# A change to a kernel

A Trainium2 kernel in raw Bass. Each change is traced through the code before it is run; then its result is given, and at the end why.

## The inputs

From the reference program:

~~~python
D_MODEL = 1024
BATCH = 1
SEQ = 256
DEPTH = 2
PL_DIM = 256
N_EVEN = (DEPTH + 1) // 2
N_ODD = DEPTH // 2
CONV_A_WIDTH = D_MODEL
CONV_A_KERNEL = 3
GDN_HEADS = 8
GDN_HEAD_DIM = 128
GDN_WIDTH = GDN_HEADS * GDN_HEAD_DIM
GDN_CONV_KERNEL = 4
GDN_CHUNK = 64
HGRN_HEAD_DIM = 128
HGRN_WIDTH = 2 * D_MODEL
HGRN_HEADS = HGRN_WIDTH // HGRN_HEAD_DIM
HGRN_CHUNK = 32
EVEN_IN = 4 * CONV_A_WIDTH + 4 * GDN_WIDTH + 2 * GDN_HEADS
EVEN_MIX = CONV_A_WIDTH + GDN_WIDTH
ODD_IN = 4 * HGRN_WIDTH
ODD_MIX = HGRN_WIDTH
DEEPNORM_ALPHA = (2.0 * DEPTH) ** 0.25
DEEPNORM_BETA = (8.0 * DEPTH) ** -0.25
NORM_EPS = 1e-5
DEPTH_2 = 1
N_MIXERS = 3
RMS_EPS = 1e-6
BLOCK = 128
NEG = -1e30
SWA_HEAD_DIM = 64
SWA_HEADS = D_MODEL // SWA_HEAD_DIM
SWA_KV_HEADS = SWA_HEADS // 8
SWA_GROUP = SWA_HEADS // SWA_KV_HEADS
WINDOW = 128
SB_HEAD_DIM = 64
SB_HEADS = D_MODEL // SB_HEAD_DIM
RET_QK_DIM = 256
RET_HEADS = D_MODEL // RET_QK_DIM
RET_V_DIM = 2 * RET_QK_DIM
D_FF = 4 * D_MODEL
def setup_inputs(seed=0):
    out = dict(first_inputs(seed))
    for name, value in second_inputs(seed + 1).items():
        if name != "x":
            out[name + "_2"] = value
    return out
def setup_inputs(seed=0):
    import zlib
    import numpy as np
    out = dict(_drawn_inputs(seed))
    spreads = {}
    factors = {'gdn_norm_g': 8.0,
     'lower_bounds': 8.0,
     'hgrn_norm_g': 8.0,
     'attn_norm_2': 6.432,
     'mlp_norm_2': 9.416,
     'final_norm_2': 8.113,
     'swa_sinks_2': 8.0}
    for name, (base, spread) in spreads.items():
        noise = np.random.default_rng([zlib.crc32(name.encode()), seed]).standard_normal(out[name].shape)
        drawn = base * np.exp(spread * noise) if base else spread * noise
        out[name] = __import__('jax').numpy.asarray(drawn.astype(out[name].dtype))
    for name, factor in factors.items():
        out[name] = (out[name] * factor).astype(out[name].dtype)
    return out
~~~

## The kernel

This version passes the check below. Parts that the changes do not touch are left out, as marked.

~~~python
from contextlib import ExitStack
import concourse.bass as bass
from concourse import mybir
F32 = mybir.dt.float32
F32R = mybir.dt.float32r
I32 = mybir.dt.int32
ALU = mybir.AluOpType
ACT = mybir.ActivationFunctionType
AX_X = mybir.AxisListType.X
P = 128
T = 256
NT = T // P
D = 1024
KT = D // P
COLS = 512
RAWK = 4
SPLK = 2
NRAW = 6
# ... lines 19 to 23 left out
AD = 64
# ... lines 25 to 30 left out
C_ID, C_UPTO, C_AFTER, C_ONES = 0, P, 2 * P, 3 * P
# ... lines 32 to 39 left out
GD_PARTS = ("gd_k", "gd_q", "gd_v", "gd_z")
GD_COLUMNS = {"gd_q": 0, "gd_k": 1, "gd_v": 2, "gd_z": 3}
HG_PARTS = ("hg_f", "hg_q", "hg_v", "hg_z")
HG_COLUMNS = {"hg_q": 0, "hg_f": 1, "hg_v": 2, "hg_z": 3}
SKEW = 10
# ... lines 45 to 47 left out
FIRST_OUT = FIRST_YA + 4 * KT
GD_STEPS = FIRST_OUT + SKEW
def load_list():
    def chunks(name, first, n):
        return [(name, first + i, 0, half) for i in range(n) for half in range(2)]
    def out_projection(name):
        first = [(name, c, 0, half) for c in range(2) for half in range(2)]
        return first + [(name, c, 1, half) for half in range(2) for c in range(2)]
    out = [(name, pair, 0, 0) for pair in range(GH // 2) for name in GD_PARTS]
    out += chunks("hcbz", 0, KT) + out_projection("out_even")
# ... lines 58 to 64 left out
LOADS = load_list()
SPLITS = 2 * len(LOADS)
FIRST_SPLIT = {}
# ... lines 68 to 78 left out
GROUPS = [("x_t", 0), ("x_t", 1)] + [(name, p) for p in range(GH // 2) for name in ("gd_kq", "gd_vz")] + [("hcbz", j) for j in range(KT)]
# ... lines 80 to 103 left out
LG = 3 * P + 2
OUT = ("out_even", "out_odd")
def part_count(layer, first, second):
    return 4 * layer + 2 * first + second + 1
def build(nc, a, consts, out):
    with ExitStack() as ctx:
        def sem(name):
            return ctx.enter_context(nc.semaphore(name))
        def sb(name, shape, dt=F32, stack=ctx):
            return stack.enter_context(nc.sbuf_tensor(name, shape, dt))
        raw = sb("raw", [P, NRAW, SPLK * COLS])
        whi = sb("whi", [P, NSPL, SPLK * COLS], F32R)
        wlo = sb("wlo", [P, NSPL, SPLK * COLS], F32R)
# ... lines 117 to 120 left out
        xtok = sb("xtok", [P, NT, D])
        x_hi = sb("x_hi", [P, KT, T], F32R)
        x_lo = sb("x_lo", [P, KT, T], F32R)
        ya_hi = sb("ya_hi", [P, KT, T], F32R)
        ya_lo = sb("ya_lo", [P, KT, T], F32R)
# ... lines 126 to 133 left out
        ident = con[:, C_ID:C_ID + P]
        upto = con[:, C_UPTO:C_UPTO + P]
        after = con[:, C_AFTER:C_AFTER + P]
# ... lines 137 to 142 left out
        with ExitStack() as ph:
# ... lines 144 to 148 left out
            tail_w = sb("tail_w", [P, KT, 16], stack=ph)
            tail_hi = sb("tail_hi", [P, KT, 16], F32R, stack=ph)
            tail_lo = sb("tail_lo", [P, KT, 16], F32R, stack=ph)
# ... lines 152 to 178 left out
        zt = sb("zt", [P, NT, D])
        gb = sb("gb", [P, 2, D])
        eg = sb("eg", [P, 2, COLS])
# ... lines 182 to 188 left out
        with ExitStack() as ph:
            qa = sb("qa", [P, KT, T], stack=ph)
# ... lines 191 to 211 left out
        x_loaded = [sem("x_loaded0"), sem("x_loaded1")]
        consts_loaded = sem("consts_loaded")
        stacks_loaded = sem("stacks_loaded")
        tail_loaded = sem("tail_loaded")
# ... lines 216 to 254 left out
        ya_hi_done = sem("ya_hi_done")
        ya_ready = sem("ya_ready")
        gdn_gates = sem("gdn_gates")
        gdn_products = sem("gdn_products")
        gdn_vector = sem("gdn_vector")
        gdn_exp = sem("gdn_exp")
        gdn_squares = sem("gdn_squares")
        gdn_level = sem("gdn_level")
        gdn_both = sem("gdn_both")
        gdn_rstd = sem("gdn_rstd")
        gdn_hi = sem("gdn_hi")
        gdn_ready = sem("gdn_ready")
        r_done = sem("r_done")
        mean_done = sem("mean_done")
        rstd_done = sem("rstd_done")
        row_spread = sem("row_spread")
        out_half = sem("out_half")
        ln_mean = sem("ln_mean")
        ln_rstd = sem("ln_rstd")
        ln_done = sem("ln_done")
        ln_turned = sem("ln_turned")
        ln_hi = sem("ln_hi")
        ln_ready = sem("ln_ready")
        gate_half = sem("gate_half")
        x2_turned = sem("x2_turned")
        x2_gained = sem("x2_gained")
        x2_hi = sem("x2_hi")
        x2_ready = sem("x2_ready")
        gate_tanh = sem("gate_tanh")
        x2_done = sem("x2_done")
        lb_diff = sem("lb_diff")
        lb_exp = sem("lb_exp")
        lb_done = sem("lb_done")
        hg_act = sem("hg_act")
        hg_decay = sem("hg_decay")
        hg_q = sem("hg_q")
        hg_v = sem("hg_v")
        hg_z = sem("hg_z")
        hg_ranked = sem("hg_ranked")
        hg_moved = sem("hg_moved")
        hg_level_mm = sem("hg_level_mm")
        hg_picked = sem("hg_picked")
        hg_cross_mm = sem("hg_cross_mm")
        hg_cross = sem("hg_cross")
        hg_o = sem("hg_o")
        hg_sq = sem("hg_sq")
        hg_sum = sem("hg_sum")
        hg_rs = sem("hg_rs")
        hg_yg = sem("hg_yg")
        hg_y = sem("hg_y")
        hg_hi = sem("hg_hi")
        hg_ready = sem("hg_ready")
        att_in = sem("att_in")
        att_neg = sem("att_neg")
        att_exp = sem("att_exp")
        att_t = sem("att_t")
        att_pt = sem("att_pt")
        att_sink = sem("att_sink")
        o_half = sem("o_half")
        mlp_turned = sem("mlp_turned")
        mlp_gained = sem("mlp_gained")
        mlp_hi = sem("mlp_hi")
        mlp_ready = sem("mlp_ready")
        att_scale = sem("att_scale")
        att_root = sem("att_root")
        att_o = sem("att_o")
        att_hi = sem("att_hi")
        att_ready = sem("att_ready")
        relu_done = sem("relu_done")
        a_hi_done = sem("a_hi_done")
        a_ready = sem("a_ready")
        final_done = sem("final_done")
        vec_chain, act_chain = sem("vec_chain"), sem("act_chain")
        def pair_of(name, i):
# ... lines 329 to 334 stand in the diff
            def rows(w, n=SPLK):
                return w[k0:k0 + n * P, :].rearrange("(k p) c -> p k c", p=P)
            def wide(w):
# ... lines 338 to 346 stand in the diff
            if name == "pl":
                return a["w_pl"][i][part * P:(part + 1) * P, :].rearrange("(k p) c -> p k c", p=P)
            tensor, layer, col = {"out_even": ("w_out_even", 0, i), "out_odd": ("w_out_odd", 0, i), "gate": ("w_pl_gate", i // 2, i % 2),
                                  "q_att": ("swa_w_qkv_2", 0, i), "o_att": ("swa_w_o_2", 0, i),
                                  "up": ("mlp_w_up_2", 0, i), "down": ("mlp_w_down_2", 0, i)}[name]
            w = a[tensor][layer]
            return rows(w[:, col * COLS:(col + 1) * COLS])
        ready_at = []
        total = [0] * NRAW
        for u in range(SPLITS):
            total[u % NRAW] += 16 * {"kv_att": 6, "hcbz": 2}.get(LOADS[u // 2][0], 1)
            ready_at.append(total[u % NRAW])
        def score_block(t, head, b):
            return lg[:, t % 3, LG * head + (P + 1) * b:LG * head + (P + 1) * b + P]
        def ranked(p, n):
            if n == 3:
                return q0[:, p % 2, :].rearrange("p (m b c) -> p m b c", b=2, c=64)
            return hw[:, n % 2, :].rearrange("p (m c r) -> p m c r", c=4, r=4 ** n)[:, :, 0:2, :]
        block = ctx.enter_context(nc.Block())
        @block.sync
        def _(sp):
            def load_x(c):
                cols = slice(c * COLS, (c + 1) * COLS)
                for i in range(NT):
                    sp.dma_start(xtok[:, i, cols], a["x"][0, i * P:(i + 1) * P, cols]).then_inc(x_loaded[c], 16)
            load_x(0)
            for u in range(SPLITS):
                c, part, slot = LOADS[u // 2], u % 2, u % NRAW
                if u == 1:
                    load_x(1)
                if u == NRAW:
                    for row, name in ((CONV_A, "conv_a_w"), (LB, "lower_bounds"), (LNG, "ln_g"), (LNB, "ln_b"), (ATTN, "attn_norm_2"),
                                      (MLPN, "mlp_norm_2"), (GDNG, "gdn_norm_g"), (HGRNG, "hgrn_norm_g")):
                        src = a[name][0] if name == "conv_a_w" else a[name]
                        src = src.rearrange("k (t p) -> (k t) p", p=P)
                        sp.dma_start(GAF[row:row + src.shape[0], 1, 0:P], src).then_inc(stacks_loaded, 16)
                if u >= NRAW:
                    sp.wait_ge(lo_done, u - NRAW + 1)
                dst = raw[:, slot, :]
                if c[0] == "kv_att":
                    k0 = (c[3] * RAWK + part * SPLK) * P
                    w = a["swa_w_qkv_2"][0][k0:k0 + SPLK * P, AH * AD:AH * AD + 2 * P]
                    w = w.rearrange("(k p) c -> p k c", p=P)
                    d = dst.rearrange("p (k c) -> p k c", k=SPLK)
                    for j in range(4):
                        sp.dma_start(d[:, :, j * AD:(j + 1) * AD], w[:, :, (j // 2) * AD:(j // 2 + 1) * AD]).then_inc(raw_ready[slot], 16)
                    for r in range(2):
                        sp.dma_start(d[:, :, (2 + r) * P:(3 + r) * P], w[:, :, P:2 * P]).then_inc(raw_ready[slot], 16)
                elif c[0] == "hcbz":
                    d, w = dst.rearrange("p (k s c) -> p k s c", k=SPLK, s=4), weights(c, part)
                    for k in range(SPLK):
                        sp.dma_start(d[:, k], w[:, k]).then_inc(raw_ready[slot], 16)
                else:
                    w = weights(c, part)
                    sp.dma_start(dst.rearrange("p (k c) -> p k c", k=w.shape[1]), w).then_inc(raw_ready[slot], 16)
            for i in range(NT):
                sp.wait_ge(final_done, 2 * i + 1)
                sp.dma_start(out[0, i * P:(i + 1) * P, 0:COLS], zt[:, i, 0:COLS]).then_inc(stored, 16)
        @block.gpsimd
        def _(pool):
            def scales(t):
                pool.wait_ge(att_root, t + 1)
                for first, n in ((0, 2), (2, 1)):
                    o = bass.AP(lg, (t % 3) * 2 * LG + first * (P + 1), [[3 * 2 * LG, P], [LG, 2], [P + 1, n], [1, P]])
                    scale = rsum[:, t % 2, first:first + 2].unsqueeze(2).unsqueeze(3).broadcast_to([P, 2, n, P])
                    ins = pool.tensor_tensor(o, o, scale, ALU.mult)
                ins.then_inc(att_scale, 1)
            for u in range(SPLITS):
                pool.wait_ge(hi_done, u + 1)
                if u >= NSPL:
                    pool.wait_ge(split_used, u - NSPL + 1)
                slot, half = u % NSPL, SPLK * COLS // 2
                first = half if u < FIRST_SPLIT[("up", 0, 0)] else 0
                if first:
                    pool.tensor_tensor(wlo[:, slot, 0:half], unit_slot(u)[:, 0:half], whi[:, slot, 0:half].bitcast(F32), ALU.subtract)
                pool.tensor_tensor(wlo[:, slot, first:2 * half], unit_slot(u)[:, first:2 * half], whi[:, slot, first:2 * half].bitcast(F32),
                                   ALU.subtract).then_inc(lo_done, 1)
                beside = u - FIRST_SPLIT[("q_att", 1, 0)] - AHEAD
                for t in {1: (0,), 2: (1,), 3: (2, 3, 4), 4: (5, 6), 5: (7,)}.get(beside, ()):
                    scales(t)
        @block.tensor
        def _(pe):
            at = {"unit": 0}
            def group_start(name, i):
                if BEFORE[(name, i)] > 0:
                    pe.wait_ge(pair_free[PAIR[(name, i)]], BEFORE[(name, i)])
            def three(out_, lw, rw, start, stop, l_cols=None):
                (lh, ll), (rh, rl_) = lw, rw
                pe.matmul(out_, lh, rh, start=start, stop=False, skip_group_check=True)
                pe.matmul(out_, lh, rl_, start=False, stop=False, skip_group_check=True)
                return pe.matmul(out_, ll, rh, start=False, stop=stop, skip_group_check=True)
            def unit_ready(u=None):
                if u is None:
                    u = at["unit"]
                    at["unit"] += 1
                pe.wait_ge(lo_done, u + 1)
                slot = u % NSPL
                return (whi[:, slot, :].rearrange("p (k c) -> p k c", k=SPLK), wlo[:, slot, :].rearrange("p (k c) -> p k c", k=SPLK))
            def feature_unit(name, i, q, xh, xl, tiles=4):
                if q == 0:
                    group_start(name, i)
                wh, wl = unit_ready()
                bank = pair_of(name, i)
                for kk in range(SPLK):
                    k = q * SPLK + kk
                    for t in range(tiles):
                        cols = slice(t * P, (t + 1) * P)
                        last = three(bank[t // 2][:, (t % 2) * T:(t % 2 + 1) * T], (wh[:, kk, cols], wl[:, kk, cols]),
                                     (xh[:, k, :], xl[:, k, :]), start=(k == 0 and t % 2 == 0), stop=(k == KT - 1))
                return last
            def token_unit(name, i, q, xh, xl, start, stop):
                wh, wl = unit_ready()
                bank = pair_of(name, i)
                for kk in range(SPLK):
                    k = q * SPLK + kk
                    for t in range(NT):
                        tok = slice(t * P, (t + 1) * P)
                        last = three(bank[t][:, :], (xh[:, k, tok], xl[:, k, tok]), (wh[:, kk, :], wl[:, kk, :]),
                                     start=start and kk == 0, stop=stop and kk == SPLK - 1)
                return last
            def dense_feature(name, i, q, xh, xl):
                feature_unit(name, i, q, xh, xl).then_inc(split_used, 1)
            def transposes(name, first, src, source_ready, counts, halves=range(2)):
                for c in halves:
                    pe.wait_ge(source_ready, counts[c])
                    group_start(name, first + c)
                    bank = pair_of(name, first + c)
                    for b in range(2):
# ... lines 475 to 481 stand in the diff
                tok = slice(t * P, (t + 1) * P)
                for kk in range(SPLK):
                    k = q * SPLK + kk
                    last = three(bank[:, :], (xh[:, k, tok], xl[:, k, tok]), (wh[:, kk, :], wl[:, kk, :]),
                                 start=start and kk == 0, stop=stop and kk == SPLK - 1)
                return last
            def part_transposes(layer, c, t, signal):
                bank = pair_of(OUT[layer], c)[t]
                for j in range(4):
                    k = 4 * c + j
                    last = pe.transpose(bank[:, j * P:(j + 1) * P], xtok[:, t, k * P:(k + 1) * P], ident)
                last.then_inc(signal, 1)
            def ln_transposes(layer, t):
                for c in range(2):
                    pe.wait_ge(ln_done, part_count(layer, t, c))
                    part_transposes(layer, c, t, ln_turned)
            def x2_transposes(layer, c, t):
                pe.wait_ge(x2_done, part_count(layer, c, t))
                part_transposes(layer, c, t, x2_turned)
            def layer_tail(layer):
                first = at["unit"] - SKEW
                at["unit"] = FIRST_SPLIT[("gate", 2 * layer, 0)] + 8
                for t in range(NT):
                    for n in range(SKEW, 16):
                        c, q = n // 2 % 2, n % 2 + 2 * (n // 4 % 2)
                        if t == 0:
                            pe.wait_ge((gdn_ready, hg_ready)[layer], (0, 4)[layer] + q + 1)
                        last = token_half(first + n, pair_of(OUT[layer], c)[t], t, q, yb_hi, yb_lo, False, q == 3)
                        if t == 1:
                            last.then_inc(split_used, 1)
                        elif q == 3:
                            last.then_inc(out_half, 1)
                        if t == 1 and n == 14:
                            ln_transposes(layer, 0)
                    if t == 0:
                        p_transposes(layer)
                pe.wait_ge(p_ready, layer + 1)
                for k in range(2):
                    wh, wl = unit_ready(first + 16 + k)
                    for t in range(NT):
                        tok = slice(t * P, (t + 1) * P)
                        for c in range(2):
                            cols = slice(c * COLS, (c + 1) * COLS)
                            w = [x[:, :, :].rearrange("p k c -> p (k c)")[:, cols] for x in (wh, wl)]
                            last = three(SB[2 * t + c][:, :], (p_hi[:, k, tok], p_lo[:, k, tok]), w, start=(k == 0), stop=(k == 1))
                    last.then_inc(split_used, 1)
                for c in range(2):
                    for t in range(NT):
                        for q in range(4):
                            pe.wait_ge(ln_ready, part_count(layer, t, q // 2))
                            last = token_half(first + 18 + 4 * c + q, pair_of(OUT[layer], c)[t], t, q, ya_hi, ya_lo, q == 0, q == 3)
                            if t == 1:
                                last.then_inc(split_used, 1)
                            elif q == 3:
                                last.then_inc(gate_half, 1)
                            if (c, t, q) == (0, 0, 1):
                                ln_transposes(layer, 1)
                            if (c, t, q) == (1, 0, 0):
                                x2_transposes(layer, 0, 0)
                            if (c, t, q) == (1, 0, 3):
                                x2_transposes(layer, 0, 1)
                            if (c, t, q) == (1, 1, 2):
                                x2_transposes(layer, 1, 0)
            def p_transposes(layer):
                pe.wait_ge(p_loaded, 16 * (layer + 1))
                for k in range(2):
                    for t in range(NT):
                        last = pe.transpose(SB[0][:, k * T + t * P:k * T + (t + 1) * P], ptk[:, t, k * P:(k + 1) * P], ident)
                last.then_inc(p_t, 1)
            pe.wait_ge(consts_loaded, 16)
            transposes("x_t", 0, xtok, x_loaded[0], [32, 32], range(1))
            transposes("x_t", 0, xtok, x_loaded[1], [32, 32], range(1, 2))
            def tail():
                pe.wait_ge(tail_low, 1)
                for k in range(KT):
                    last = three(SB[1][0:16, 0:T], (tail_hi[:, k, :], tail_lo[:, k, :]), (x_hi[:, k, :], x_lo[:, k, :]),
                                 start=(k == 0), stop=(k == KT - 1))
                last.then_inc(tail_out, 1)
            def tail_turn():
                pe.wait_ge(tail_rows, 1)
                for t in range(NT):
                    last = pe.transpose(SB[1][:, T + 16 * t:T + 16 * t + 16], hs[0:16, t * P:(t + 1) * P], ident[0:16, 0:16])
                last.then_inc(tail_turned, 1)
            def wide_unit(half, bank, xh, xl, tokens_out=False, u=None):
# ... lines 566 to 570 left out
                for kk in range(4):
                    k = 4 * half + kk
                    for j in range(2):
# ... lines 574 to 578 left out
                        last = three(bank[:, j * T:(j + 1) * T], *ops, start=(k == 0 and j == 0), stop=(k == KT - 1))
                return last
            def gd_dense(n):
                p, part, half = n // 8, GD_PARTS[n // 2 % 4], n % 2
                group = "gd_kq" if part in ("gd_k", "gd_q") else "gd_vz"
# ... lines 584 to 587 left out
                wide_unit(half, pair_of(group, p)[1 if part in ("gd_q", "gd_z") else 0], x_hi, x_lo).then_inc(split_used, 1)
# ... lines 589 to 604 left out
            def gdn(half, s):
                for g in range(2):
# ... lines 607 to 634 left out
                    for u, h in enumerate(heads):
# ... lines 636 to 642 left out
                        elif s == 2:
                            last = pe.transpose(A[:, o], unit(EL[:, g, :], u), ident)
                            if g == 1:
                                last = pe.matmul(B[:, o], gt[:, 5, 1, h:h + 1].broadcast_to([P, P]), upto, start=True, stop=True)
                        elif s == 3:
                            pe.transpose(A[:, o], kT[:, h, tok], ident)
                            last = pe.transpose(B[:, o], vT[:, h, tok], ident)
# ... lines 650 to 665 left out
                    if 6 <= s < 16 and s % 2 == 0:
                        last.then_inc(gdn_level, 1)
                        for u in range(4):
                            last = pe.transpose(B[:, u * P:(u + 1) * P], unit(XN[:, g, :], u), ident)
# ... lines 670 to 689 left out
            for n in range(GD_STEPS):
# ... lines 691 to 696 left out
                if n == 1:
                    pe.wait_ge(taps_loaded, 16)
                    pe.transpose(SB[0][:, 0:STACK_A], stA, ident[0:STACK_A, 0:STACK_A]).then_inc(stack_t, 1)
# ... lines 700 to 703 left out
                if n == 11:
                    pe.wait_ge(stacks_loaded, 128)
                    pe.transpose(SB[2][:, 0:STACK_B], stB, ident[0:STACK_B, 0:STACK_B]).then_inc(stack_t, 1)
# ... lines 707 to 714 left out
            def hg_dense(g):
                p, part, half = g // 8, HG_PARTS[g // 2 % 4], g % 2
                group = "qf" if part in ("hg_f", "hg_q") else "vz"
# ... lines 718 to 722 left out
                last = wide_unit(half, pair_of(group, p)[1 if part in ("hg_f", "hg_z") else 0], x_hi, x_lo, part == "hg_v",
# ... lines 724 to 794 left out
            def root_row():
                for i in range(NT):
                    last = pe.matmul(SB[0][:, i * P:(i + 1) * P], mv[:, i, 2:3].broadcast_to([P, P]), ident, start=True, stop=True)
# ... lines 798 to 807 left out
            for q in range(4):
                wh, wl = unit_ready()
                for kk in range(SPLK):
                    k = q * SPLK + kk
                    for t in range(2):
                        cols = slice(t * P, (t + 1) * P)
                        three(bank[0][:, t * T:(t + 1) * T], (wh[:, kk, cols], wl[:, kk, cols]), (x_hi[:, k, :], x_lo[:, k, :]),
                              start=(k == 0 and t == 0), stop=(k == KT - 1))
                        last = three(bank[1][:, t * P:(t + 1) * P], (x_hi[:, k, cols], x_lo[:, k, cols]),
                                     (wh[:, kk, 2 * P:3 * P], wl[:, kk, 2 * P:3 * P]), start=(k == 0 and t == 0), stop=(k == KT - 1))
# ... lines 818 to 823 left out
            def mlp_transposes(c, t):
                pe.wait_ge(r_done, 2 * t + c + 1)
                bank = pair_of("o_att", c)[t]
                for j in range(4):
                    k = 4 * c + j
                    last = pe.transpose(bank[:, j * P:(j + 1) * P], xtok[:, t, k * P:(k + 1) * P], ident)
                last.then_inc(mlp_turned, 1)
            dense_feature("q_att", 1, 0, x_hi, x_lo)
            for t in range(11):
                if t < 8:
# ... lines 834 to 839 left out
                    for j in range(2):
                        part = slice(j * AD, (j + 1) * AD)
                        pe.matmul(bank[j][:, 0:T], qa[part, t, P:T], ka[part, t // 4, :], start=True, stop=True)
                        last = pe.matmul(bank[j][:, T:T + P], qa[part, t, 0:P], ka[part, t // 4, 0:P], start=True, stop=True)
# ... lines 844 to 848 left out
                if 2 <= t < 10:
# ... lines 850 to 853 left out
                    for j in range(6):
                        b = high_banks[:, j * P:(j + 1) * P]
                        head, block_ = (j // 2, j % 2) if j < 4 else (j - 4, 2)
                        last = pe.transpose(b, score_block(r, head, block_), ident)
                    last.then_inc(att_t, 1)
                if t >= 3:
# ... lines 860 to 864 left out
                    for j in range(2):
                        part = slice(j * AD, (j + 1) * AD)
                        probs = pt[:, r % 2, :]
                        pe.matmul(SB[r % 2][part, 0:P], va[:, 0, v], probs[:, (4 + j) * P:(5 + j) * P], start=True, stop=True)
                        pe.matmul(SB[r % 2][part, P:T], va[:, 0, v], probs[:, 2 * j * P:(2 * j + 1) * P], start=True, stop=False)
                        last = pe.matmul(SB[r % 2][part, P:T], va[:, 1, v], probs[:, (2 * j + 1) * P:(2 * j + 2) * P], start=False, stop=True)
                    last.then_inc(att_o, 1)
            first = at["unit"]
            at["unit"] += 4
            for t, c, q in ((0, 0, 2), (0, 1, 2), (0, 0, 3), (0, 1, 3), (1, 0, 2), (1, 0, 3), (1, 1, 2), (1, 1, 3)):
                pe.wait_ge(att_ready, 2 * q + 2)
                last = token_half(first + 2 * c + q - 2, pair_of("o_att", c)[t], t, q, ya_hi, ya_lo, False, q == 3)
# ... lines 877 to 883 left out
                    mlp_transposes(1, 0)
                if (t, c, q) == (1, 1, 2):
                    mlp_transposes(0, 1)
            for c in range(8):
                for q in range(4):
                    if c == 0:
                        pe.wait_ge(mlp_ready, 3 + q // 2)
                    dense_feature("up", c, q, x_hi, x_lo)
                    if c == 0 and q == 0:
                        mlp_transposes(1, 1)
                if c == 0:
                    pe.wait_ge(rstd_done, 2)
                    root_row()
            for g in range(4):
                for c in range(2):
                    if g == 0:
                        group_start("down", c)
                    for q in range(4):
                        ch = (8 * g + 2 * q) // 4
                        pe.wait_ge(a_ready, 2 * ch + q % 2 + 1)
                        ah, al = act_tiles(ch)
                        wh, wl = unit_ready()
                        bank = pair_of("down", c)
                        for kk in range(SPLK):
                            for t in range(NT):
                                tok = slice(t * P, (t + 1) * P)
                                k = 2 * (q % 2) + kk
                                last = three(bank[t][:, :], (ah[:, k, tok], al[:, k, tok]), (wh[:, kk, :], wl[:, kk, :]),
                                             start=(g == 0 and q == 0 and kk == 0), stop=(g == 3 and q == 3 and kk == 1))
                        last.then_inc(split_used, 1)
        @block.scalar
        def _(act):
            raised = {}
            at = {"unit": 0}
            def link(ins, sem_=act_chain):
                ins.then_inc(sem_, 1)
                settle(sem_)
            def settle(sem_):
                raised[id(sem_)] = raised.get(id(sem_), 0) + 1
                act.wait_ge(sem_, raised[id(sem_)])
            def tables(name):
                if at.get("tables") != name:
                    at["tables"] = name
                    act.preload_act_table_set(name)
            def split_until(end):
                while at["unit"] < min(end, SPLITS):
                    u = at["unit"]
                    act.wait_ge(raw_ready[u % NRAW], ready_at[u])
                    if u >= NSPL:
                        act.wait_ge(split_used, u - NSPL + 1)
                        act.wait_ge(lo_done, u - NSPL + 1)
                    act.activation(whi[:, u % NSPL, :], unit_slot(u), ACT.Copy).then_inc(hi_done, 1)
                    at["unit"] += 1
            def group_ready(name, i):
                if (name, i) in UNITS_DONE:
                    act.wait_ge(split_used, UNITS_DONE[(name, i)])
                else:
                    act.wait_ge(turned, TURNED[(name, i)])
            def take_hi(src, hi, base, parts=range(4)):
                for b in parts:
                    act.wait_ge(xf_done, base + b + 1)
                    act.activation(hi[:, 2 * b:2 * b + 2, :], src[:, b % 2, :].rearrange("p (k t) -> p k t", k=2), ACT.Copy).then_inc(xhi_done, 1)
                    settle(xhi_done)
            def take_p(layer):
                act.wait_ge(p_t, layer + 1)
                act.activation(p_hi[:, :, :], SB[0][:, :].rearrange("p (k t) -> p k t", k=2), ACT.Copy).then_inc(p_hi_done, 1)
                settle(p_hi_done)
            def load_rows(layer):
                act.dma_start(ptk[:, :, :], a["p"][layer, 0].rearrange("(t p) c -> p t c", p=P)).then_inc(p_loaded, 16)
                act.dma_start(gb[:, 0, :], a["ln_g"][layer:layer + 1, :].broadcast_to([P, D])).then_inc(norm_rows, 16)
                act.dma_start(gb[:, 1, :], a["ln_b"][layer:layer + 1, :].broadcast_to([P, D])).then_inc(norm_rows, 16)
            def rstd(n, eps):
                tables(LOG_TABLES)
                act.wait_ge(mean_done, n + 1)
                link(act.activation(mv[:, :, 2:3], mv[:, :, 1:2], ACT.Ln, bias=eps))
# ... lines 959 to 965 stand in the diff
            tables(SILU_TABLES)
            take_hi(xf0, x_hi, 0, range(2))
# ... lines 968 to 974 stand in the diff
                act.wait_ge(tail_turned, 1)
                act.activation(gt[:, 0:2, :, :].rearrange("p s t h -> p t s h"),
                    SB[1][:, T:T + 32].rearrange("p (t s h) -> p t s h", t=2, s=2), ACT.Copy).then_inc(tail_copied, 1)
                settle(tail_copied)
                link(act.activation(gt[:, 2, :, :], gt[:, 0, :, :], ACT.Tanh, scale=0.5))
                tables(LOG_TABLES)
                act.wait_ge(rows_loaded, 32)
                act.activation(gate_rows[:, 0, :], gate_rows[:, 0, :], ACT.Exp).then_inc(gates_tanh, 1)
                settle(gates_tanh)
                act.wait_ge(gates_abs, 1)
                link(act.activation(gt[:, 4, :, :], gt[:, 4, :, :], ACT.Exp))
                act.activation(gt[:, 4, :, :], gt[:, 4, :, :], ACT.Ln, bias=1.0).then_inc(gates_log, 1)
                settle(gates_log)
                tables(SILU_TABLES)
            PART = {"k": (0, GH, 0), "q": (1, 0, 1), "v": (2, 2 * GH, 0)}
            def conv_taps(p, part):
                si, col, b = PART[part]
                group_ready("gd_" + part, p)
                bank = pair_of("gd_vz" if part == "v" else "gd_kq", p)[b]
                if p == 0 and part == "k":
                    act.wait_ge(cols_taken, 1)
                if p > 0 and part == "k":
                    act.wait_ge(k_sums, p)
                for i in range(2):
                    w = 3 * 24 + GD_COLUMNS["gd_" + part] * GH + 2 * p + i
                    cols = slice(i * T, (i + 1) * T)
                    act.activation(cv[:, si, cols], bank[:, cols], ACT.Identity, scale=colA[:, w:w + 1]).then_inc(conv_tap, 1)
                    settle(conv_tap)
            def conv_gate(p, part):
                si = PART[part][0]
                act.wait_ge(conv_done, 2 * (3 * p + si) + 2)
                dst = {"k": kT, "q": qT, "v": vT}[part][:, 2 * p:2 * p + 2, :]
                act.activation(dst, cv[:, si, :].rearrange("p (h t) -> p h t", h=2), ACT.Silu).then_inc(conv_silu, 1)
                settle(conv_silu)
                if part == "k":
                    act.activation(cv[:, 0, :].rearrange("p (h t) -> p h t", h=2), dst, ACT.Square).then_inc(k_squares, 1)
                    settle(k_squares)
            def gain(p):
                group_ready("gd_z", p)
                act.activation(szb[:, 2 * p:2 * p + 2, :], pair_of("gd_vz", p)[1][:, :].rearrange("p (h t) -> p h t", h=2), ACT.Silu).then_inc(z_gain, 1)
                settle(z_gain)
                act.sem_inc(pair_free[PAIR[("gd_vz", p)]], 1)
            def key_norms(half):
                hh = slice(4 * half, 4 * half + 4)
                act.wait_ge(k_taken, 2 * half + 2)
                link(act.activation(kn[:, 1, :, hh], kn[:, 0, :, hh], ACT.Ln, bias=1e-6))
                link(act.activation(kn[:, 2, :, hh], kn[:, 1, :, hh], ACT.Exp, scale=-0.5))
                act.activation(kn[:, 3, :, hh], kn[:, 1, :, hh], ACT.Exp, scale=-1.0).then_inc(k_norms, 1)
                settle(k_norms)
            def gdn(half, s):
                for g in range(2):
                    A, B = SB[2 * g], SB[2 * g + 1]
                    if s == 0:
                        act.wait_ge(gdn_products, pe_step(half, 0, g))
                        link(act.activation(A[:, :], A[:, :], ACT.Exp))
                        act.activation(B[:, :], B[:, :], ACT.Exp).then_inc(gdn_exp, 1)
                        settle(gdn_exp)
                    if s == 2 and g == 1:
                        act.wait_ge(gdn_products, pe_step(half, 2, 1))
                        act.activation(B[:, :], B[:, :], ACT.Exp).then_inc(gdn_exp, 1)
                        settle(gdn_exp)
                    if s == 18:
                        act.wait_ge(gdn_vector, dve_step(half, 17, 0))
                        hh = 4 * half + 2 * g
                        link(act.activation(B[:, :].rearrange("p (h t) -> p h t", h=2), qT[:, hh:hh + 2, :], ACT.Square,
                                            scale=(EPS * P * Q_SPREAD) ** 0.5))
                    if s == 19:
                        act.wait_ge(gdn_products, pe_step(half, 19, g))
                        act.activation(EL[:, g, :], A[:, :], ACT.Square).then_inc(gdn_squares, 1)
                        settle(gdn_squares)
                    if s == 20:
                        act.wait_ge(gdn_products, pe_step(half, 20, g))
                        link(act.activation(B[:, :], B[:, :], ACT.Ln, scale=1.0 / P, bias=EPS * Q_SPREAD * 1e-6))
                        act.activation(B[:, :], B[:, :], ACT.Exp, scale=-0.5).then_inc(gdn_rstd, 1)
                        settle(gdn_rstd)
# ... lines 1050 to 1075 left out
            for n in range(GD_STEPS):
# ... lines 1077 to 1100 left out
                for j in range(KT):
# ... lines 1102 to 1158 left out
            def layer_end(layer):
                first = FIRST_SPLIT[(OUT[layer], 0, 0)]
                split_until(first + 16)
                tables(LOG_TABLES)
                take_p(layer)
                split_until(first + 17)
                tile_rstd(layer, 0)
                split_until(first + 21)
                ln_high(layer, 0)
                split_until(first + 22)
                tile_rstd(layer, 1)
                split_until(first + 24)
# ... lines 1171 to 1173 left out
                split_until(first + 27)
                gate_at(layer, 0, 1)
                split_until(first + 28)
# ... lines 1177 to 1179 left out
                split_until(first + 30)
# ... lines 1181 to 1272 left out
            act.dma_start(gb[:, 0, :], a["final_norm_2"].rearrange("(o n) -> o n", o=1).broadcast_to([P, D])).then_inc(norm_rows, 16)
            split_until(FIRST_SPLIT[("q_att", 1, 0)] + AHEAD)
            def sinks(t):
                rows = lg[:, t % 3, :].rearrange("p (h c) -> p h c", h=2)[:, :, P:2 * P + 2:P + 1]
                act.activation(rows, sink_row[:, 2 * t:2 * t + 2].unsqueeze(2).broadcast_to([P, 2, 2]), ACT.Copy, scale=-1.0).then_inc(att_sink, 1)
# ... lines 1278 to 1281 left out
            for t in range(11):
                if t < 4:
                    split_until(FIRST_SPLIT[("q_att", 1, 0)] + t + 1 + AHEAD)
                if t < 8:
                    act.wait_ge(att_neg, t + 1)
                    for r in range(4):
                        head, tile = r % 2, r // 2
                        part = lg[:, t % 3, LG * head:LG * head + 2 * P + 1] if tile == 0 else lg[:, t % 3, LG * head + 2 * P + 1:LG * (head + 1)]
                        act.activation(part, part, ACT.Exp, bias=st_att[:, t % 2, 0, r:r + 1], scale=-1.0,
# ... lines 1291 to 1329 left out
            act.dma_start(out[0, 0:P, COLS:D], zt[:, 0, COLS:D]).then_inc(stored, 16)
            act.wait_ge(final_done, 4)
            act.dma_start(out[0, P:T, COLS:D], zt[:, 1, COLS:D]).then_inc(stored, 16)
            act.wait_ge(stored, 64)
        @block.vector
        def _(vec):
# ... lines 1336 to 1349 left out
            def take(name, first, src, hi, lo, base, gain=None, offset=None, parts=range(4)):
                def low(b):
                    vec.wait_ge(xhi_done, base + b + 1)
                    vec.tensor_tensor(lo[:, 2 * b:2 * b + 2, :], src[:, b % 2, :].rearrange("p (k t) -> p k t", k=2),
                        hi[:, 2 * b:2 * b + 2, :].bitcast(F32), ALU.subtract).then_inc(x_ready, 1)
                    settle(x_ready)
                for b in parts:
                    c, half = b // 2, b % 2
                    if half == 0:
                        group_ready(name, first + c)
                    bank = pair_of(name, first + c)[half]
                    if gain is None:
                        vec.tensor_copy(src[:, b % 2, :], bank[:, :]).then_inc(xf_done, 1)
                        settle(xf_done)
                    else:
                        for j in range(2):
                            k = 2 * b + j
                            o, i_ = src[:, b % 2, j * T:(j + 1) * T], bank[:, j * T:(j + 1) * T]
# ... lines 1368 to 1373 left out
                    if half == 1:
                        free(name, first + c)
# ... lines 1376 to 1381 left out
            vec.tensor_tensor(tail_lo[:, :, :], tail_w[:, :, :], tail_hi[:, :, :].bitcast(F32), ALU.subtract).then_inc(tail_low, 1)
# ... lines 1383 to 1424 left out
            def conv(p, part, i):
                si, b = {"k": (0, 0), "q": (1, 1), "v": (2, 0)}[part]
                n = 2 * (3 * p + si) + i
                vec.wait_ge(conv_tap, 2 * (3 * p + si) + 2)
                bank = pair_of("gd_vz" if part == "v" else "gd_kq", p)[b]
                for back in range(1, 4):
                    w = (3 - back) * 24 + GD_COLUMNS["gd_" + part] * GH + 2 * p + i
# ... lines 1432 to 1447 left out
            def gdn(half, s):
                for g in range(2):
# ... lines 1450 to 1465 left out
                    elif s == 2:
# ... lines 1467 to 1473 left out
                        link(vec.tensor_tensor(four(XN[:, g, :]), four(XN[:, g, :]), all4(ident), ALU.add))
                        link(vec.tensor_tensor(four(XT[:, g, :]), four(XT[:, g, :]), all4(ident), ALU.add))
# ... lines 1476 to 1545 left out
            for n in range(GD_STEPS):
# ... lines 1547 to 1567 left out
                for j in range(KT):
# ... lines 1569 to 1586 left out
            def part_stats(c, i):
                link(vec.bn_stats(stats[:, i, c, :], xtok[:, i, c * COLS:(c + 1) * COLS]))
# ... lines 1589 to 1595 left out
            def out_residual(layer, t):
                for c in range(2):
# ... lines 1598 to 1601 left out
                    bank, cols = pair_of(OUT[layer], c)[t], slice(c * COLS, (c + 1) * COLS)
# ... lines 1603 to 1605 left out
            def ln_gain(layer, t):
                vec.wait_ge(norm_rows, 32 * (layer + 1))
                for c in range(2):
                    bank, cols = pair_of(OUT[layer], c)[t], slice(c * COLS, (c + 1) * COLS)
                    link(vec.scalar_tensor_tensor(bank[:, :], bank[:, :], mv[:, t, 0:1], gb[:, 0, cols], ALU.subtract, ALU.mult))
            def ln_offset(layer, t):
                vec.wait_ge(ln_rstd, 2 * layer + t + 1)
                for c in range(2):
                    bank, cols = pair_of(OUT[layer], c)[t], slice(c * COLS, (c + 1) * COLS)
# ... lines 1615 to 1622 left out
            def gated(layer, c, t):
# ... lines 1624 to 1626 left out
                bank, o = SB[2 * t + c], xtok[:, t, c * COLS:(c + 1) * COLS]
# ... lines 1628 to 1694 left out
            def hg_diagonal(p):
# ... lines 1696 to 1698 left out
                vec.copy_predicated(four(AA[:, p % 2, :]), all4(ident).bitcast(I32), four(SB[0])).then_inc(hg_picked, 1)
# ... lines 1700 to 1808 left out
            def scores(t):
# ... lines 1810 to 1814 left out
                rows = lg[:, t % 3, :].rearrange("p (h c) -> p h c", h=2)
# ... lines 1816 to 1823 left out
                link(vec.tensor_reduce(st_att[:, par, 0, 0:2], rows[:, :, 0:2 * P + 1], AX_X, ALU.min))
                vec.tensor_reduce(st_att[:, par, 0, 2:4], rows[:, :, 2 * P + 1:LG], AX_X, ALU.min).then_inc(att_neg, 1)
# ... lines 1826 to 1849 left out
            def o_residual(c, t):
# ... lines 1851 to 1854 left out
                o = xtok[:, t, c * COLS:(c + 1) * COLS]
# ... lines 1856 to 1902 left out
            for c in range(2):
                group_ready("down", c)
                for i in range(NT):
                    o = xtok[:, i, c * COLS:(c + 1) * COLS]
# ... lines 1907 to 1913 left out
            for i in range(NT):
                vec.wait_ge(rstd_done, 3 + i)
                for c in range(2):
                    cols = slice(c * COLS, (c + 1) * COLS)
                    vec.scalar_tensor_tensor(zt[:, i, cols], xtok[:, i, cols], mv[:, i, 2:3], gb[:, 0, cols], ALU.mult, ALU.mult).then_inc(final_done, 1)
                    settle(final_done)
def shape_constants():
# ... lines 1921 to 1932 left out
    for n, s in enumerate((1, 4, 16)):
        same = np.arange(P)[:, None] // (4 * s) == np.arange(P // (4 * s))[None, :]
        block = np.arange(P) // s % 4
        rows = np.stack([block == b for b in (0, 0, 0, 1, 2, 1)], 1)
        mask = (same[:, :, None] & rows[:, None, :])[:, :, :, None].repeat(s, 3)
# ... lines 1938 to 1944 left out
_INS = ["x", "p", "w_in_even", "conv_a_w", "conv_b_w", "a_log", "dt_bias", "gdn_norm_g", "w_out_even", "w_in_odd",
        "lower_bounds", "hgrn_norm_g", "w_out_odd", "ln_g", "ln_b", "w_pl", "w_pl_gate", "attn_norm_2", "mlp_norm_2",
        "final_norm_2", "swa_w_qkv_2", "swa_sinks_2", "swa_w_o_2", "mlp_w_up_2", "mlp_w_down_2"]
def kernel(**inputs):
# ... lines 1949 to 1961 left out
    out = nc.dram_tensor("out_0_dram", (1, T, D), F32, kind="ExternalOutput").ap()
# ... lines 1963 to 1965 left out
~~~

## The check

Each version is built for the chip and then run in the instruction-level simulator with its race detector on. The run must end, and the outputs must be finite and agree with the reference within bounds. A version can fail by a data race, a semaphore race, a deadlock, NaN or inf, wrong values, a read of memory that it has not written, or a refusal by the build. The simulator fills memory that was never written with NaN and refuses most reads of bytes that still belong to an earlier tile.

## Change 1, to the kernel above

~~~diff
--- before.py
+++ after.py
@@ -329,6 +329,8 @@
             return DB[PAIR[(name, i)]]
         def unit_slot(u):
             return raw[:, u % NRAW, :]
+        def x_rows(half):
+            return a["w_in_even"][0][half * COLS:(half + 1) * COLS, :].rearrange("(p k) c -> p k c", k=RAWK)
         def weights(c, part):
             name, i, g, half = c
             k0 = (g * KT + half * RAWK + part * SPLK) * P
@@ -338,9 +340,9 @@
                 return w[part * RAWK * P:(part + 1) * RAWK * P, :].rearrange("(k p) c -> p k c", p=P)
             if name in GD_COLUMNS:
                 first = (4 + GD_COLUMNS[name]) * D + i * 2 * P
-                return wide(a["w_in_even"][0][:, first:first + 2 * P])
+                return x_rows(part)[:, :, first:first + 2 * P]
             if name == "hcbz":
-                return rows(a["w_in_even"][0][:, 0:4 * D]).rearrange("p k (s c) -> p k s c", s=4)[:, :, :, i * P:(i + 1) * P]
+                return x_rows(half)[:, part * SPLK:(part + 1) * SPLK, 0:4 * D].rearrange("p k (s c) -> p k s c", s=4)[:, :, :, i * P:(i + 1) * P]
             if name in HG_COLUMNS:
                 first = HG_COLUMNS[name] * 2 * D + i * 2 * P
                 return wide(a["w_in_odd"][0][:, first:first + 2 * P])
@@ -475,7 +477,8 @@
                         for j in range(2):
                             for t in range(NT):
                                 k = 4 * c + 2 * b + j
-                                last = pe.transpose(bank[b][:, j * T + t * P:j * T + (t + 1) * P], src[:, t, k * P:(k + 1) * P], ident)
+                                last = pe.transpose(bank[b][:, j * T + t * P:j * T + (t + 1) * P],
+                                                    src[:, t, c * COLS:(c + 1) * COLS].rearrange("p (q r) -> p r q", r=RAWK)[:, k % RAWK, :], ident)
                     last.then_inc(turned, 1)
             def token_half(u, bank, t, q, xh, xl, start, stop):
                 wh, wl = unit_ready(u)
@@ -959,7 +962,8 @@
                 act.activation(mv[:, :, 2:3], mv[:, :, 2:3], ACT.Exp, scale=-0.5).then_inc(rstd_done, 1)
                 settle(rstd_done)
             act.dma_start(con[:, 0:C_NEG], consts[:, 0:C_NEG]).then_inc(consts_loaded, 16)
-            act.dma_start(tail_w[:, :, :], a["w_in_even"][0][:, 8 * D:8 * D + 16].rearrange("(k p) c -> p k c", p=P)).then_inc(tail_loaded, 16)
+            for half in range(2):
+                act.dma_start(tail_w[:, half * RAWK:(half + 1) * RAWK, :], x_rows(half)[:, :, 8 * D:8 * D + 16]).then_inc(tail_loaded, 16)
             act.dma_start(stA, a["conv_b_w"][0].rearrange("k (t p) -> (k t) p", p=P)).then_inc(taps_loaded, 16)
             act.dma_start(gate_rows[:, 0, :], a["a_log"][0:1, :].broadcast_to([P, GH])).then_inc(rows_loaded, 16)
             act.dma_start(gate_rows[:, 1, :], a["dt_bias"][0:1, :].broadcast_to([P, GH])).then_inc(rows_loaded, 16)
@@ -968,7 +972,7 @@
             split_until(1)
             take_hi(xf0, x_hi, 0, range(2, 4))
             split_until(AHEAD)
-            act.wait_ge(tail_loaded, 16)
+            act.wait_ge(tail_loaded, 32)
             act.activation(tail_hi[:, :, :], tail_w[:, :, :], ACT.Copy).then_inc(tail_split, 1)
             settle(tail_split)
             def gates():
~~~

### Trace

1. Hunks in order.
 - (a) New helper `x_rows(half)`: a view of `w_in_even[0]` rows `half*512..half*512+511`, split `"(p k) c -> p k c"` with k=4.
 - (b) `weights` for the `GD_COLUMNS` names and for `hcbz` takes its rows from that view. The destination is `raw`.
 - (c) In `transposes`, the source columns of tile k become a stride-4 selection inside half c of `src`. The destination banks are unchanged.
 - (d) The `tail_w` load becomes two DMAs, each raising `tail_loaded` by 16.
 - (e) ScalarE's wait on `tail_loaded` rises from 16 to 32.

2. The row map. `"(p k) c"` with k=4 makes p the slow index, so `x_rows(half)[p, k]` is row `half*512 + 4p + k`. Half 0, p=0 gives rows 0,1,2,3; p=127 gives 508..511. Half 1, p=127, k=3 gives 1023. All 1024 rows appear once and none lies outside. `EVEN_IN` is 4096+4096+16 = 8208 columns.

3. Does the transposed x carry the same map? The source is `src[:, t, c*COLS:(c+1)*COLS].rearrange("p (q r) -> p r q", r=RAWK)[:, k % RAWK, :]`. Element q is feature `c*512 + 4q + k%4`, and it lands on partition q of the output. The output tile is `k = 4*c + 2*b + j`.
 - First trip, c=0,b=0,j=0: k=0, features 0,4,...,508.
 - Middle, c=0,b=1,j=1: k=3, features 3,7,...,511.
 - c=1,b=0,j=0: k=4, k%4=0, features 512,516,...
 - Last, c=1,b=1,j=1: k=7, features 515,519,...,1023.
 So tile k, partition p holds feature `(k//4)*512 + 4p + k%4`, which is the row of `x_rows(k//4)[p, k%4]`. The two maps agree.

4. Is the order of tiles kept between the bank and `x_hi`? The write goes to `bank[b][:, j*T+t*P:...]`. `take` copies bank `half` of group c into `src[:, b % 2, :]`, and `take_hi` writes it to `hi[:, 2*b:2*b+2, :]` with b running 0..3, that is tiles 2b and 2b+1. Those lines do not change, so tile k stays at index k.

5. Does the stride-4 read touch x columns that have not arrived? For c=0 it spans columns 0..511 and for c=1 512..1023. `load_x(c)` fills exactly `c*COLS:(c+1)*COLS` for both i, raising `x_loaded[c]` to 32. The PE calls wait for `[32, 32]` on `x_loaded[0]` with `range(1)` and on `x_loaded[1]` with `range(1, 2)`. A permutation over all 1024 features would have broken this; one inside each half does not. That closes at `pe.wait_ge(source_ready, counts[c])`.

6. Is the strided operand legal on TensorE? It has dim 0 of 128 partitions and one free dim of step 4, count 128: fp32, start offset a multiple of 4 bytes. The Trainium skill's SBUF page requires partitions from dim 0 only, with later dims as element steps inside the row; the last element of a half is at column 511 or 1023, inside the row of `xtok`. The output slice is still 128 contiguous fp32, so each bank receives 4*128*4 = 2048 bytes. A 16-byte step costs read speed only.

7. The GD weights. A GD load is `(name, pair, 0, 0)`; `u % 2` is `part`. The new return is `x_rows(part)[:, :, first:first+256]`, shape [128, 4, 256]. `wide` gave rows `part*512...` split `"(k p) c -> p k c"`, also [128, 4, 256]. The sync code uses `k=w.shape[1]` = 4, so `dst` is 4*256 = 1024 columns, a full slot. `wide_unit` consumes block kk as `k = 4 * half + kk`, with `half = n % 2`. For n=0, tiles 0..3 meet rows `4p+kk`; for n=1, tiles 4..7 meet rows `512+4p+kk`. Matched. The largest `first` is (4+3)*1024+768 = 7936, ending at 8192.

8. The hcbz weights. The load is `("hcbz", j, 0, half)`. The view is `x_rows(half)[:, part*2:part*2+2, 0:4096]`, then `"p k (s c) -> p k s c"` with s=4, and 128 columns of each s: [128, 2, 4, 128]. The sync loop sends `d[:, k], w[:, k]`, each [128, 4, 128], two DMAs, as `ready_at` counts with `"hcbz": 2`. In unit order q = 2*half+part, and `feature_unit` uses `k = q*SPLK + kk` = 4*half+2*part+kk. For half=1, part=1, kk=1 that is tile 7 against row 512+4p+3. Matched. The exact hcbz call is left out, but this is the tile order the old `rows` with `k0` also required.

9. DMA legality. The partition of the SBUF side stays in dim 0, 128 entries, and the DRAM side's partition step is 4 rows. Runs remain 1 KiB for GD, 512 B for hcbz and 64 B for the tail. Each destination element is named once.

10. The tail. Half 0 fills `tail_w[:, 0:4, :]` and half 1 fills `4:8`, each [128, 4, 16] from columns 8192..8207, ending at exactly 8208. Tile k again holds row `(k//4)*512+4p+k%4`. Two DMAs raise one semaphore to 32, so could a wait pass early? The DMA page warns that a value below the full sum names no particular transfer. Here `act.wait_ge(tail_loaded, 32)` is the full sum, so both have landed before `tail_hi` is written. VectorE's `tail_lo` reads `tail_w` and `tail_hi`; its wait stands in lines left out, but reading `tail_hi` calls for ScalarE's `tail_split`, which follows the wait for 32.

11. Does any other consumer see the permuted layout? Residuals read `xtok`, whose bytes are unchanged. `ln_transposes`, `x2_transposes` and `mlp_transposes` have their own plain slices, and their weights go through `rows` or `wide`, still defined, or, for `kv_att`, through the sync block's own `"(k p) c -> p k c"` slice, which is unchanged. The printed calls of `transposes` are the two for `x_t`. Layer 0's printed uses of that x are the tail, the GD units and hcbz, all drawn from `w_in_even` through `x_rows`. Output features come from columns and keep their order.

12. Names and neighbours. `x_rows` is defined before `weights` in `build` and is visible in the scalar block. The loop variable `half` there does not collide with printed helpers, which take `half` as a parameter. The extra DMA on the ACT queue only precedes `stA` and the row loads, which have their own semaphores.

13. Weighing. The change permutes the contraction index identically on x and on every printed weight that meets it; only the fp32 summation order differs. The riskiest access is the strided read of `xtok`, closed by `x_loaded[c]` at 32 per half together with the matching map of step 3. Left to doubt are the lines left out that might call `transposes` for another source or wait on `tail_loaded`. The forecast is a pass.

Verdict before the run: it passes the check (chance of passing: 92 in 100).

### Result

The version passed the check. It also gave the right result on a Trainium2 chip.

## Why change 1 passed

A near version failed with a data race:

~~~text
RaceCondition: Single-core race (core 0)
READ(xtok) without proper synchronization with prior op WRITE(xtok) that updates x_loaded1 to 16, but this READ only waited on x_loaded1 >= 0. The prior op is SDMA packets on HWDGE queue of SP (qSPDynamicHW) engines 0,1,2,3,4,5,6,7,8,9,10,11,12,13,14,15 (#3 on engine 0).
Prior Instruction I-55 :  SP DMACopy out=[dt.float32@xtok_set+512:[[2048, 128], [1, 512]]] in=[dt.float32@in_x_dram_set+512:[[1024, 128], [1, 512]]] queue=qSPDynamicHW mode=Copy oob_is_err=True cce_op=AluOpType.bypass single_packet=False ant_dge_precooked=True  update:S[x_loaded1]+=16
[cut]
~~~

From that version to this one:

~~~diff
--- before.py
+++ after.py
@@ -330,4 +330,6 @@
         def unit_slot(u):
             return raw[:, u % NRAW, :]
+        def x_rows(half):
+            return a["w_in_even"][0][half * COLS:(half + 1) * COLS, :].rearrange("(p k) c -> p k c", k=RAWK)
         def weights(c, part):
             name, i, g, half = c
@@ -339,9 +341,7 @@
             if name in GD_COLUMNS:
                 first = (4 + GD_COLUMNS[name]) * D + i * 2 * P
-                return a["w_in_even"][0][:, first:first + 2 * P].rearrange("(p k) c -> p k c", k=KT)[:, part * RAWK:(part + 1) * RAWK, :]
+                return x_rows(part)[:, :, first:first + 2 * P]
             if name == "hcbz":
-                k = half * RAWK + part * SPLK
-                w = a["w_in_even"][0][:, 0:4 * D].rearrange("(p k) (s c) -> p k s c", k=KT, s=4)
-                return w[:, k:k + SPLK, :, i * P:(i + 1) * P]
+                return x_rows(half)[:, part * SPLK:(part + 1) * SPLK, 0:4 * D].rearrange("p k (s c) -> p k s c", s=4)[:, :, :, i * P:(i + 1) * P]
             if name in HG_COLUMNS:
                 first = HG_COLUMNS[name] * 2 * D + i * 2 * P
@@ -479,5 +479,5 @@
                                 k = 4 * c + 2 * b + j
                                 last = pe.transpose(bank[b][:, j * T + t * P:j * T + (t + 1) * P],
-                                                    src[:, t, :].rearrange("p (c k) -> p k c", k=KT)[:, k, :], ident)
+                                                    src[:, t, c * COLS:(c + 1) * COLS].rearrange("p (q r) -> p r q", r=RAWK)[:, k % RAWK, :], ident)
                     last.then_inc(turned, 1)
             def token_half(u, bank, t, q, xh, xl, start, stop):
@@ -963,5 +963,6 @@
                 settle(rstd_done)
             act.dma_start(con[:, 0:C_NEG], consts[:, 0:C_NEG]).then_inc(consts_loaded, 16)
-            act.dma_start(tail_w[:, :, :], a["w_in_even"][0][:, 8 * D:8 * D + 16].rearrange("(p k) c -> p k c", k=KT)).then_inc(tail_loaded, 16)
+            for half in range(2):
+                act.dma_start(tail_w[:, half * RAWK:(half + 1) * RAWK, :], x_rows(half)[:, :, 8 * D:8 * D + 16]).then_inc(tail_loaded, 16)
             act.dma_start(stA, a["conv_b_w"][0].rearrange("k (t p) -> (k t) p", p=P)).then_inc(taps_loaded, 16)
             act.dma_start(gate_rows[:, 0, :], a["a_log"][0:1, :].broadcast_to([P, GH])).then_inc(rows_loaded, 16)
@@ -972,5 +973,5 @@
             take_hi(xf0, x_hi, 0, range(2, 4))
             split_until(AHEAD)
-            act.wait_ge(tail_loaded, 16)
+            act.wait_ge(tail_loaded, 32)
             act.activation(tail_hi[:, :, :], tail_w[:, :, :], ACT.Copy).then_inc(tail_split, 1)
             settle(tail_split)
~~~

The contraction index of layer 0's x is permuted on both operands, so the sum is unchanged only if x tiles and `w_in_even` rows use one map. Tile k, partition p holds feature `(k//4)*512 + 4p + k%4` through `src[:, t, c * COLS:(c + 1) * COLS].rearrange("p (q r) -> p r q", r=RAWK)[:, k % RAWK, :]`, and `x_rows(half)` gives the same rows to the GD, hcbz and tail weights.

It could most easily have broken in the reach of that strided read. `xtok` arrives in column halves, each with its own semaphore: the first call waits only on `x_loaded[0]`, the second on `x_loaded[1]`. The slice `c * COLS:(c + 1) * COLS` keeps each group's reads inside the half it waited for.

The near version read `src[:, t, :].rearrange("p (c k) -> p k c", k=KT)[:, k, :]`, step 8 over all 1024 columns. Its c=0 transposes therefore touched columns 512 and up while having waited only on `x_loaded[0]`. The message says this: a read of `xtok` that "only waited on x_loaded1 >= 0" against I-55, which writes `xtok_set+512`. The message is cut before the reader; it is likely one of those first `pe.transpose` instructions. The rule is in the code: each half has its own semaphore.

The trace in hindsight. The forecast was right. Step 5 decided it: a map "over all 1024 features would have broken this; one inside each half does not", which is what the near run shows. Steps 3, 7, 8 and 10 close the value risk; recounted, the maps agree, and 32 is the full sum of the two tail DMAs.



Step 8 rested on the left-out hcbz call, step 10 on VectorE's left-out wait, and steps 11 and 13 on left-out callers of `transposes` and waits on `tail_loaded`. The pass settles these for this version in the simulator; the separate chip run gave the right result.

To carry over. When a load is split into column halves with one semaphore each, and a change makes a reader strided or permuted, check that each read's full column span stays inside the half it waited for, and that the weights' rows follow the same permutation.
